# A change to a kernel

A Trainium2 kernel in raw Bass. Each change is traced through the code before it is run; then its result is given, and at the end why.

## The inputs

From the reference program:

~~~python
D_MODEL = 2048
BATCH = 1
SEQ = 256
DEPTH = 1
DEC_BATCH = 8
DEC_SEQ = 1
PAST_LEN = 2048
PAGE_SIZE = 128
D_MIX = D_MODEL
W_LRU = D_MIX // 2
W_SSD = D_MIX - W_LRU
LRU_HEADS = 16
LRU_BLOCK = W_LRU // LRU_HEADS
LRU_C = 8.0
SSD_HEAD_DIM = 64
SSD_HEADS = W_SSD // SSD_HEAD_DIM
SSD_GROUPS = 2
SSD_HPG = SSD_HEADS // SSD_GROUPS
SSD_STATE = 128
SSD_CHUNK = 128
CONV_W = 4
SSD_CONV_DIM = W_SSD + 2 * SSD_GROUPS * SSD_STATE
IN_COLS = 2 * W_LRU + W_SSD + SSD_CONV_DIM + SSD_HEADS
D_FF = 5632
N_MOD = 9
EPS = 1e-6
kernel_name = "hymba_style_rglru_ssd_macaron_decoder_step"
~~~

The reference program's inputs, by name, type and shape:

~~~text
x_prompt: float32 [1, 256, 2048]
x_sample: float32 [8, 1, 2048]
c_prompt: float32 [1, 2048]
c_sample: float32 [8, 2048]
state_lru_h: float32 [1, 8, 1024]
state_lru_conv: float32 [1, 8, 3, 1024]
state_ssm: float32 [1, 8, 16, 64, 128]
state_ssd_conv: float32 [1, 8, 3, 1536]
w_ada: float32 [1, 2048, 18432]
b_ada: float32 [1, 18432]
g_ffn1: float32 [1, 2048]
w_up1: float32 [1, 2048, 11264]
w_down1: float32 [1, 5632, 2048]
g_mix: float32 [1, 2048]
w_in: float32 [1, 2048, 4624]
lru_conv_w: float32 [1, 4, 1024]
lru_conv_b: float32 [1, 1024]
lru_wa: float32 [1, 16, 64, 64]
lru_ba: float32 [1, 1024]
lru_wi: float32 [1, 16, 64, 64]
lru_bi: float32 [1, 1024]
lru_lambda: float32 [1, 1024]
ssd_conv_w: float32 [1, 4, 1536]
ssd_conv_b: float32 [1, 1536]
ssd_dt_bias: float32 [1, 16]
ssd_A_log: float32 [1, 16]
ssd_D: float32 [1, 16]
ssd_norm_g: float32 [1, 1024]
w_out: float32 [1, 2048, 2048]
g_ffn2: float32 [1, 2048]
w_up2: float32 [1, 2048, 11264]
w_down2: float32 [1, 5632, 2048]
w_ada_f: float32 [2048, 4096]
b_ada_f: float32 [4096]
g_final: float32 [2048]
~~~

## The kernel

This version passes the check below. Parts that the changes do not touch are left out, as marked.

~~~python
from contextlib import ExitStack
import concourse.bass as bass
from concourse import mybir
F32 = mybir.dt.float32
F32R = mybir.dt.float32r
ALU = mybir.AluOpType
ACT = mybir.ActivationFunctionType
AX_X = mybir.AxisListType.X
P = 128
D = 2048
KD = D // P
NT = 256
NB = 8
COLS = NT + NB
FF = 5632
KF = FF // P
NCHUNK = 2
KC = KF // NCHUNK
UPS = KC // 2
QS = KD // 4
UNITS = QS * UPS
DNS = KD // 2
W = 1024
KW = W // P
# ... lines 25 to 28 left out
KX = CONV_C // P
IN_COLS = 2 * W + W + CONV_C + NHEAD
EPS = 1e-6
PAIR = 256
# ... lines 33 to 36 left out
SH1, SC1, G1, SH2, SC2, G2, SH3, SC3, G3, SHF, SCF = range(11)
S_FF1 = 0
S_XBC = S_FF1 + NCHUNK * (UPS + DNS)
# ... lines 40 to 44 left out
S_END = S_FF2 + NCHUNK * (UPS + DNS)
# ... lines 46 to 89 left out
        self.eng, self.sem, self.n = eng, sem, 0
# ... lines 91 to 96 left out
    def link(self, ins):
        self.add(ins)
        self.wait()
def build(nc, ins, outs):
    with ExitStack() as ctx:
        def sb(name, shape, dt=F32):
            return ctx.enter_context(nc.sbuf_tensor(name, shape, dt))
        def sem(name):
            return ctx.enter_context(nc.semaphore(name))
# ... lines 106 to 112 left out
        mods = sb("mods", [P, 11, KD, 9])
        gain = sb("gain", [P, KD, 9])
        ident = sb("ident", [P, P])
        tri = sb("tri", [P, P])
        ones = sb("ones", [P, P])
        cT = sb("cT", [P, KD, 32])
        eps = sb("eps", [P, 1])
        rstd = sb("rstd", [P, COLS])
        sumsq = sb("sumsq", [P, 2, COLS])
        part = sb("part", [P, 2, COLS])
        part2 = sb("part2", [P, 2, COLS])
        samp = sb("samp", [P, KD, NB])
        silu_g = sb("silu_g", [P, 2, COLS])
        ntile = sb("ntile", [P, 4, NT])
# ... lines 127 to 132 left out
        def layout(entries):
            at, made = base, []
            for name, shape, dt in entries:
                made.append(nc.alloc_sbuf_tensor_at(name, shape, dt, offset=at))
                size = 4
                for n in shape[1:]:
                    size *= n
                at += -(-size // 32) * 32
            assert at <= base + room, (entries[0][0], at - base, room)
            return made
        ada, act_hi, act_lo = layout([
            ("ada", [P, 4, D], F32), ("act_hi", [P, KC, COLS], F32R), ("act_lo", [P, KC, COLS], F32R)])
        ada_sum = outcol[:, 0:512]
        _, first, rowbuf = layout([
            ("ada_s", [P, 4, D], F32), ("first", [P, 4, D], F32), ("rowbuf", [P, E_TILES, P], F32)])
        xrows = raw[:, 2:4, :]
        latebuf = mods[:, 5:11, :, :].rearrange("p a k r -> p (a k r)")[
# ... lines 150 to 157 stand in the diff
            ("xbc", [P, KX, COLS], F32),
            ("out_l", [P, KW, COLS], F32),
            ("cin", [P, 2, 2, CPAD], F32), ("cfull", [P, 2, COUT], F32),
            ("cval", [P, 2, COLS], F32),
            ("xdt", [P, W], F32), ("xdec", [P, W], F32), ("btok", [P, 2, P], F32),
# ... lines 163 to 171 left out
            ("dts_f", [P, KW, NB], F32), ("dcs_f", [P, KW, NB], F32), ("xsdt", [P, KW, NB], F32),
# ... lines 173 to 182 left out
        main = ctx.enter_context(nc.psum_tensor("main", [P, 4, 512], F32))
        b4, b5, b6, b7 = (ctx.enter_context(nc.psum_tensor(f"b{n}", [P, 512], F32))
# ... lines 185 to 191 left out
        drained = [sem("drained_even"), sem("drained_odd")]
        ada_used, ada_copied = sem("ada_used"), sem("ada_copied")
        ada_turned, mod_ready = sem("ada_turned"), sem("mod_ready")
# ... lines 195 to 200 left out
        sumsq_ready, sumsq_spread, std_ready = sem("sumsq_ready"), sem("sumsq_spread"), sem("std_ready")
        aff_ready, hhi_ready, h_ready = sem("aff_ready"), sem("hhi_ready"), sem("h_ready")
# ... lines 203 to 215 left out
            sem(n) for n in ("gate_made", "gate_taken", "decay_tanh", "decay_ready", "sqrt_ready",
                             "hl_ready", "out_l_ready", "ix_ready"))
        col_spread, spread_done = sem("col_spread"), sem("spread_done")
        st_in = [sem(f"st_in{i}") for i in range(4)]
        st_out = [sem(f"st_out{i}") for i in range(4)]
# ... lines 221 to 228 stand in the diff
        w_in = ins["w_in"][0].rearrange("(k p) n -> p k n", p=P)
        w_out = ins["w_out"][0].rearrange("(k p) n -> p k n", p=P)
        w_ada = ins["w_ada"][0].rearrange("(k p) n -> p k n", p=P)
        w_ada_f = ins["w_ada_f"].rearrange("(k p) n -> p k n", p=P)
        ssm_in = ins["state_ssm"][0].rearrange("b (t q) p n -> t (q p) b n", q=2)
# ... lines 234 to 241 left out
        g_of = {n: smallcol(n, KD) for n in ("g_ffn1", "g_mix", "g_ffn2", "g_final")}
        plan = []
        def ffn_plan(f, s, e, o):
            for c in range(NCHUNK):
                if (f, c) == (0, 0):
                    s, e, o = s + UPS, e + UNITS, o + UNITS
                else:
                    plan.append(("up", s, UPS, 1, e, o, (f, c)))
                    s, e, o = s + UPS, e + UPS, o + UPS
                plan.append(("down", s, DNS // 2, 2, e, o, (f, c)))
                s, e, o = s + DNS, e + DNS // 2, o + DNS // 2
            return s, e, o
        s, e, o = ffn_plan(0, 0, 0, 0)
        assert s == S_XBC
        plan.append(("xbc", S_XBC, 1, 1, e, o, 0))
        plan.append(("dt", S_DT, 1, 1, e + 1, o + 1, None))
        e, o = e + 2, o + 1
        for what, n, at in (("xbc", KX // 4 - 1, S_DT + 1), ("lru", S_Z - S_LRU, S_LRU),
                            ("z", S_OUT - S_Z, S_Z), ("out", S_FF2 - S_OUT, S_OUT)):
            for t in range(n):
                plan.append((what, at + t, 1, 1, e, o, t + (what == "xbc")))
# ... lines 263 to 268 stand in the diff
            for n, count in enumerate(counts):
                per_step[at + n] = count
        step_of = [0] * 8 + [n // 4 for n in range(40)]
        products_at, vec_ends = {}, {}
        for s in sorted(per_step):
# ... lines 274 to 291 left out
            stream_landed.append(slot_landed[n % 4])
        E_DT = [g[4] for g in plan if g[0] == "dt"][0]
        XBC_AT = [(g[1], g[4], g[5]) for g in plan if g[0] == "xbc"]
        Z_AT = [(g[1], g[4], g[5]) for g in plan if g[0] == "z"]
        XL_AT = [(g[1], g[4]) for g in plan if g[0] == "lru"]
# ... lines 297 to 304 stand in the diff
            for i in range(seg[2]):
                yield i, i == seg[2] - 1
        def at_step(seg, i, k):
            kind, s0_, _, per, e0, o0, _ = seg
            s = i * per + (s0_ + k)
            if kind == "down":
                return s, i * (per // 2) + (e0 + (k + 1) // 2), i * (per // 2) + (o0 + k // 2), k % 2
            return s, i * per + (e0 + k), i * per + (o0 + k), 0
        def last_kind(n):
            return PIECE_KIND[plan[n + 1][0]] if n + 1 < len(plan) else None
        def differs(n):
            return last_kind(n) != PIECE_KIND[plan[n][0]]
        def unit_source(seg, i, k, j):
            kind, _, _, per, _, _, what = seg
# ... lines 319 to 347 left out
        def windows(r):
            return cin[:, r, :, SAMP0:SAMP0 + NB * CW].rearrange("p j (b w) -> p j b w", w=CW)
# ... lines 350 to 353 left out
        def cin_filled(idx):
            _, par, before = pair_of_conv(idx)
            return drained[par], before + 1
        def conv_params(idx, j):
            if idx < 6:
                t = 2 * idx + j
                return (lambda w: smallcol("ssd_conv_w", 1, w * KX + t)), smallcol("ssd_conv_b", 1, t)
            t = 2 * (idx - 6) + j
            return (lambda w: smallcol("lru_conv_w", 1, w * KW + t)), smallcol("lru_conv_b", 1, t)
        def row_copies(eng, copies, landed):
# ... lines 364 to 369 stand in the diff
        FIRST_PIECES = {0: (0,), 3: (1, 2, 3)}
        LATE_COPIES = [c for c in ROW_COPIES if c[2] >= E_TILES]
        def unit_pieces(u):
            for v in (2 * u + 3, 2 * u + 4):
                if v > 3:
                    yield (v // 8, v % 8, "full") if v < 2 * UNITS else (UPS, v - 2 * UNITS, "down")
        block = ctx.enter_context(nc.Block())
        @block.sync
        def _(sp):
            def ada_load(a):
                vec, k = divmod(a, KD)
                sp.wait_ge(ada_used, a - 3)
                if vec >= SHF:
                    src = w_ada_f[:, k, (vec - SHF) * D:(vec - SHF + 1) * D]
                else:
                    src = w_ada[:, k, vec * D:(vec + 1) * D]
                sp.dma_start(ada[:, k % 4, :], src).then_inc(ada_landed[k % 4], 16)
            row_copies(sp, [c for c in ROW_COPIES if c[2] < C_TILES], c_rows)
            for i in range(8):
                for v in range(2):
                    sp.dma_start(quarter_slot(i)[:, v], quarter_columns(0, i, v)).then_inc(
                        (ada_landed, first_landed)[i // 4][i % 4], 16)
            for u in range(UNITS):
                if u == 2:
                    sp.wait_ge(rows_turned, 2 + KD // 2)
                n = u - 4
                if 0 <= n < 40:
                    sp.wait_ge(ada_used, n + (5 if n >= 4 else 1))
                    q, i = stream(n)
                    if q is None:
                        sp.dma_start(ada[:, n % 4, :], w_ada[:, i, G1 * D:(G1 + 1) * D]).then_inc(ada_landed[n % 4], 16)
                    else:
                        for v in range(2):
                            sp.dma_start(quarter_slot(n % 4)[:, v], quarter_columns(q, i, v)).then_inc(ada_landed[n % 4], 16)
                if u >= 4:
                    sp.wait_ge(lo_done, 2 * u - 6)
                for g, src in enumerate(quarter_unit(u)):
                    dst = raw[:, u % 4, g * PIECE:(g + 1) * PIECE].rearrange("p (k n) -> p k n", k=4)
                    sp.dma_start(dst, src).then_inc((w_landed, u_landed)[g][u % 4], 16)
# ... lines 409 to 411 left out
            for n, seg in enumerate(plan):
                kind, s_first, _, per, _, _, what = seg
                for i, _ in turns(seg):
                    for k in range(per):
                        s = at_step(seg, i, k)[0]
                        for j in range(4):
                            sp.wait_ge(lo_done, s * 8 + (2 * j - 6))
# ... lines 419 to 421 left out
                            sp.dma_start(dst, unit_source(seg, i, k, j)).then_inc(w_landed[j], 16)
                            if j == 2:
                                for a in loads_at.get(s, ()):
                                    if a == G3 * KD:
                                        sp.wait_ge(h_ready, 3 * KD)
# ... lines 427 to 437 stand in the diff
                sp.wait_ge(st_out[i], 16 * 4)
            sp.wait_ge(stored, 16 * (len(OUT_COPIES) + 1 + 5))
        @block.gpsimd
        def _(pool):
            ch = Chain(pool, pool_chain)
            ch.link(pool.memset(ident[:, :], 0.0))
            ch.link(pool.affine_select(out=ident[:, :], in_=ident[:, :], compare_op=ALU.not_equal,
                                       fill=1.0, base=0, pattern=[[-1, P]], channel_multiplier=1))
            ch.link(pool.memset(ones[:, :], 1.0))
            pool.memset(eps[:, :], EPS)
            pool.memset(cT[:, :, :], 0.0)
            pool.affine_select(out=tri[:, :], in_=ones[:, :], compare_op=ALU.is_ge, fill=0.0,
                               base=0, pattern=[[1, P]], channel_multiplier=-1).then_inc(consts_ready, 1)
            pool.wait_ge(piece_used, 8 * S_XBC)
# ... lines 452 to 455 left out
            def history(idx):
                name, t, kk = ("state_ssd_conv", 2 * idx, KX) if idx < 6 else \
# ... lines 458 to 465 left out
            def capture(idx):
                kk, t, a, b = (KX, 2 * idx, "ssd_conv_prompt", "ssd_conv_sample") if idx < 6 else \
# ... lines 468 to 514 left out
        def _(act):
            ch = Chain(act, act_chain)
            A = nc.scalar.activation
            def hi_piece(s, m, kind):
# ... lines 519 to 522 left out
                A(split_view(w_hi, m, kind), raw_piece(m, kind), ACT.Copy).then_inc(hi_done, 1)
# ... lines 524 to 531 left out
            def ada_copy(vec):
                act.wait_ge(ada_used, vec * KD + KD)
                A(ada_sum[:, :], (b7 if vec == G1 else b4)[:, :], ACT.Copy).then_inc(ada_copied, 1)
            def quarter_copy(q):
                act.wait_ge(ada_used, 8 + UPS * q if q == 0 else 8 + UPS * (q - 1) + 8)
                A(ada_sum[:, 0:PAIR], b4[:, 0:PAIR], ACT.Copy).then_inc(ada_copied, 1)
            def quarter_hi(q, inserts):
                ks = slice(4 * q, 4 * q + 4)
                act.wait_ge(aff_ready, 5 * q + 1)
                A(h_hi[:, ks, NT:COLS], samp[:, ks, :], ACT.Copy).then_inc(hhi_ready, 1)
                for kk in range(4):
                    act.wait_ge(aff_ready, 5 * q + 2 + kk)
                    A(h_hi[:, 4 * q + kk, 0:NT], ntile[:, kk, :], ACT.Identity,
                      bias=mods[:, SH1, 4 * q + kk, 0:1]).then_inc(hhi_ready, 1)
                    for m in inserts.get(kk, ()):
                        hi_piece(0, m, "full")
            def norm_std(n, width):
                act.wait_ge(sumsq_spread, n)
                A(rstd[:, :], b6[:, 0:COLS], ACT.Sqrt, bias=eps[:, 0:1], scale=1.0 / width).then_inc(std_ready, 1)
            def norm_hi(shift, a0, s, inserts):
                act.wait_ge(aff_ready, a0 + 1)
                A(h_hi[:, :, NT:COLS], samp[:, :, :], ACT.Copy).then_inc(hhi_ready, 1)
                for k in range(KD):
                    act.wait_ge(aff_ready, a0 + 2 + k)
                    A(h_hi[:, k, 0:NT], ntile[:, k % 4, :], ACT.Identity,
                      bias=mods[:, shift, k, 0:1]).then_inc(hhi_ready, 1)
# ... lines 558 to 565 left out
            for b in range(KD // 2):
# ... lines 567 to 570 left out
                A((part, part2)[b % 2][:, :, :], x[:, 2 * b:2 * b + 2, :], ACT.Square).then_inc(square_made, 1)
# ... lines 572 to 574 left out
            def conv_first(idx):
# ... lines 576 to 589 left out
                for j in range(2):
                    w, b = conv_params(idx, j)
                    A(cfull[:, j, :], cin[:, r, j, 0:COUT], ACT.Identity, bias=b,
                      scale=w(0)).then_inc(conv0_ready, 1)
# ... lines 594 to 601 left out
            def gate_tanh(t):
# ... lines 603 to 605 left out
                for gt, bank in ((0, b4), (1, b7)):
                    A(th[:, gt, t % 2, :], bank[:, 0:COLS], ACT.Tanh, bias=half_b[:, gt, t:t + 1],
                      scale=0.5).then_inc(gate_taken, 1)
# ... lines 609 to 623 left out
            def act_tasks(kind, t, j):
# ... lines 625 to 635 left out
                if kind == "xbc":
# ... lines 637 to 648 left out
                    if u == 9:
# ... lines 650 to 652 left out
                        A(sp4[0:NB, 0:NHEAD], dA[0:NB, 2, :], ACT.Exp).then_inc(decl_ready, 1)
                if kind in ("lru", "z"):
# ... lines 655 to 661 left out
                    if r == 2:
                        for g in range(2):
                            act.wait_ge(st_made, 1)
                            A(s0t[:, g * 512:(g + 1) * 512], (b5, b6)[g][:, :], ACT.Copy).then_inc(st_placed, 1)
                    if r == 3:
                        act.wait_ge(st_made, 2)
                        for g in range(2):
                            A(s0[:, 4 * g:4 * g + 4, :], (b5, b6)[g][:, :].rearrange("p (t n) -> p t n", n=P),
                              ACT.Copy).then_inc(st_placed, 1)
# ... lines 671 to 674 left out
                if kind == "lru":
# ... lines 676 to 679 left out
                    if j == 3:
# ... lines 681 to 683 left out
                        for h in range(2):
                            by = lam2[:, 1, 2 * t + h:2 * t + h + 1]
                            A(aa[:, h, :], th[:, 0, h, :], ACT.Exp, bias=by, scale=by).then_inc(decay_ready, 1)
                        for h in range(2):
                            by = lam2[:, 0, 2 * t + h:2 * t + h + 1]
                            act.wait_ge(decay_ready, 2 * t + h + 1)
                            A(th[:, 0, h, :], th[:, 0, h, :], ACT.Tanh, bias=by, scale=by).then_inc(decay_tanh, 1)
                        act.wait_ge(decay_tanh, 2 * (t + 1))
                        A(th[:, 0, :, :], th[:, 0, :, :], ACT.Sqrt, scale=0.25).then_inc(sqrt_ready, 1)
                if (kind == "lru" and j == 0 and t) or (kind == "z" and u == 0):
# ... lines 694 to 697 left out
                    A(gel[:, :, :], main[:, 2:4, 0:COLS], ACT.Gelu_apprx_tanh).then_inc(drained[1], 1)
                if kind == "lru" and j < 2:
                    spread_copy(2 * t + j, (spread_b, spread_c)[j][:, :, :])
                if kind == "z" and u == 7:
                    act.wait_ge(piece_used, 8 * S_OUT - 2)
                    for k in range(4):
                        A(h_hi[:, k, :], out_l[:, k, :], ACT.Copy).then_inc(hhi_ready, 1)
                if kind == "z" and u in Z_SLOTS:
# ... lines 706 to 711 left out
                    A(silu_g[:, :, :], main[:, 2 * par:2 * par + 2, 0:COLS], ACT.Tanh, scale=0.5).then_inc(z_tanh, 1)
                if kind == "z" and u == 7:
                    norm_std(3, W)
                    for k in range(4, KW):
                        A(h_hi[:, k, :], out_l[:, k, :], ACT.Copy).then_inc(hhi_ready, 1)
                    act.wait_ge(piece_used, 8 * S_OUT)
                    for k in range(KW):
                        act.wait_ge(aff_ready, N2 + k + 1)
                        A(h_hi[:, KW + k, :], xbc[:, k, :], ACT.Copy).then_inc(hhi_ready, 1)
                if kind == "out":
                    if u == 2:
                        act.wait_ge(out_turned, 2)
                        A(outrow[:, 0:4, :], b5[:, :].rearrange("p (a n) -> p a n", n=P), ACT.Copy)
                        A(outrow[:, 4, :], b6[:, 0:P], ACT.Copy).then_inc(out_rows_ready, 1)
# ... lines 726 to 737 left out
            for u in range(UNITS):
# ... lines 739 to 746 left out
                if q == 0:
                    act.wait_ge(piece_used, 2 * u + 1)
                    A(acc_g[:, two, :], main[:, 0:2, 0:COLS], ACT.Copy).then_inc(drained[0], 1)
                    act.wait_ge(piece_used, 2 * u + 2)
                    A(acc_u[:, two, :], main[:, 2:4, 0:COLS], ACT.Copy).then_inc(drained[1], 1)
# ... lines 752 to 759 left out
                if q == QS - 1:
                    act.wait_ge(drained[0], u + 1)
                    act.wait_ge(act_ready, pair)
                    A(silu_g[:, :, :], acc_g[:, two, :], ACT.Silu).then_inc(silu_made, 1)
            for n, seg in enumerate(plan):
                kind, s_first, count, per, _, _, what = seg
                nxt = last_kind(n)
                for i, last in turns(seg):
                    for k in range(per):
                        s, e_, o_, par = at_step(seg, i, k)
                        follows = nxt if last and k == per - 1 else PIECE_KIND[kind]
                        for j in range(4):
                            pieces_ahead(s, j, PIECE_KIND[kind], follows)
                            if kind == "up" and j == 1:
                                act.wait_ge(piece_used, s * 8 + 4)
                                act.wait_ge(drained[1], o_)
                                A(silu_g[:, :, :], main[:, 0:2, 0:COLS], ACT.Silu).then_inc(drained[0], 1)
                            if j == 1 and s in vec_ends:
# ... lines 778 to 802 stand in the diff
            TT, TS, STT = dve.tensor_tensor, dve.tensor_scalar, dve.scalar_tensor_tensor
            def lo_piece(s, m, kind):
                v = s * 8 + m
                dve.wait_ge(hi_done, v + 1)
                TT(split_view(w_lo, m, kind), raw_piece(m, kind),
                   split_view(w_hi, m, kind).bitcast(F32), ALU.subtract).then_inc(lo_done, 1)
            def pieces_ahead(s, j, kind, nxt):
                for m in (2 * j + 3, 2 * j + 4):
                    if m == 3 and s in NORM_STEPS:
                        continue
                    if m == 10 and s + 1 in NORM_STEPS:
                        continue
                    if m < 8:
                        lo_piece(s, m, kind)
                    elif nxt is not None:
                        lo_piece(s + 1, m - 8, nxt)
            def mod_place(vec):
                dve.wait_ge(ada_turned, vec + 3)
                src = (b7 if vec == G1 else b4)[:, :].rearrange("p (q j r) -> p q j r", q=4, j=4)[:, :, :, 0:9]
                dst = mods[:, vec:vec + 1, :, :].rearrange("p a (j q) r -> p (a q) j r", q=4)
                bias = smallcol("b_ada", KD, vec * KD).rearrange(
# ... lines 824 to 826 left out
                ins_.then_inc(mod_ready, 1)
            def quarter_place(q):
                dve.wait_ge(ada_turned, q + 1)
                src = b4[:, 0:PAIR].rearrange("p (c v h r) -> p c v h r", c=2, v=2, h=2)
                for v in range(2):
                    for c in range(2):
                        k = slice(4 * q + c, 4 * q + c + 3, 2)
                        bias = smallcol("b_ada", KD, v * KD)[:, k].unsqueeze(2).to_broadcast([P, 2, 9])
                        ins_ = TT(mods[:, v, k, :], src[:, c, v, :, 0:9], bias, ALU.add)
                ins_.then_inc(mod_ready, 1)
            def quarter_gain(q):
                ks = slice(4 * q, 4 * q + 4)
                dve.wait_ge(mod_ready, q + 1)
# ... lines 840 to 844 left out
                TT(samp[:, ks, :], samp[:, ks, :], mods[:, SH1, ks, 1:9], ALU.add).then_inc(aff_ready, 1)
            def quarter_aff(q):
                if q:
                    dve.wait_ge(h_ready, 4 * q)
                for kk in range(4):
                    k = 4 * q + kk
                    STT(ntile[:, kk, :], x[:, k, 0:NT], gain[:, k, 0:1], rstd[:, 0:NT],
                        ALU.mult, ALU.mult).then_inc(aff_ready, 1)
            def quarter_lo(q, inserts):
                ks = slice(4 * q, 4 * q + 4)
                dve.wait_ge(hhi_ready, 5 * q + 1)
                TT(h_lo[:, ks, NT:COLS], samp[:, ks, :], h_hi[:, ks, NT:COLS].bitcast(F32), ALU.subtract)
                for kk in range(4):
                    k = 4 * q + kk
                    dve.wait_ge(hhi_ready, 5 * q + 2 + kk)
# ... lines 860 to 863 left out
            def make_gain(vec, name):
                dve.wait_ge(mod_ready, vec + 3)
                ch.link(STT(gain[:, :, :], mods[:, vec, :, :], 1.0,
                            g_of[name].unsqueeze(2).to_broadcast([P, KD, 9]), ALU.add, ALU.mult))
            def make_gate(vec, factor):
                dve.wait_ge(mod_ready, vec + 3)
                ch.link(TS(mods[:, vec, :, :], mods[:, vec, :, :], factor, None, ALU.mult))
            def norm_samples():
                ch.link(TT(samp[:, :, :], x[:, :, NT:COLS],
                           rstd[:, NT:COLS].unsqueeze(1).to_broadcast([P, KD, NB]), ALU.mult))
                ch.link(TT(samp[:, :, :], samp[:, :, :], gain[:, :, 1:9], ALU.mult))
            def norm(n, shift, a0, h0, s, inserts):
                dve.wait_ge(std_ready, n)
                ch.link(dve.reciprocal(rstd[:, :], rstd[:, :]))
                norm_samples()
                TT(samp[:, :, :], samp[:, :, :], mods[:, shift, :, 1:9], ALU.add).then_inc(aff_ready, 1)
                def lo(k):
                    dve.wait_ge(hhi_ready, a0 + 2 + k)
                    STT(h_lo[:, k, 0:NT], ntile[:, k % 4, :], mods[:, shift, k, 0:1],
                        h_hi[:, k, 0:NT].bitcast(F32), ALU.add, ALU.subtract).then_inc(h_ready, 1)
                for k in range(KD):
                    if k >= 4:
                        dve.wait_ge(h_ready, h0 + k - 3)
                    STT(ntile[:, k % 4, :], x[:, k, 0:NT], gain[:, k, 0:1], rstd[:, 0:NT],
                        ALU.mult, ALU.mult).then_inc(aff_ready, 1)
                    if k == 1:
                        dve.wait_ge(hhi_ready, a0 + 1)
                        TT(h_lo[:, :, NT:COLS], samp[:, :, :], h_hi[:, :, NT:COLS].bitcast(F32), ALU.subtract)
                    if k >= 1:
                        lo(k - 1)
                    if k in inserts:
                        lo_piece(s, inserts[k], "full")
                lo(KD - 1)
            def add_branch(vec, s, par, before, n0, squares):
                dve.wait_ge(piece_used, s)
                ps = main[:, 2 * par:2 * par + 2, :]
                for h in range(2):
                    xt = x[:, n0 + h:n0 + h + 1, 0:NT]
                    STT(xt, ps[:, h:h + 1, 0:NT], mods[:, vec, n0 + h:n0 + h + 1, 0:1].rearrange("p a b -> p (a b)"),
                        xt, ALU.mult, ALU.add)
                xs = x[:, n0:n0 + 2, :]
                TT(part[:, :, NT:COLS], ps[:, :, NT:COLS], mods[:, vec, n0:n0 + 2, 1:9],
                   ALU.mult).then_inc(drained[par], 1)
                dve.wait_ge(drained[par], before + 1)
                ch.link(TT(xs[:, :, NT:COLS], xs[:, :, NT:COLS], part[:, :, NT:COLS], ALU.add))
# ... lines 909 to 914 stand in the diff
                if b == 0:
                    ins_ = dve.tensor_copy(small[:, 0:C_TILES * P], bank[:, 0:C_TILES * P])
                elif b == 1:
                    ins_ = dve.tensor_copy(small[:, C_TILES * P:E_TILES * P], bank[:, 0:(E_TILES - C_TILES) * P])
                elif b < 2 + KD // 2:
# ... lines 920 to 927 left out
            def add_square(b):
                dve.wait_ge(square_made, b + 1)
                ins_ = TT(sumsq[:, :, :], sumsq[:, :, :], (part, part2)[b % 2][:, :, :], ALU.add)
                ins_.then_inc(sumsq_ready if b == KD // 2 - 1 else square_added, 1)
# ... lines 932 to 944 left out
            dve.wait_ge(std_ready, 1)
# ... lines 946 to 957 left out
            def conv_tile(idx, j, marks, w):
                tap, _ = conv_params(idx, j)
# ... lines 960 to 964 left out
            def conv_last(idx, j, marks):
                tap, _ = conv_params(idx, j)
# ... lines 967 to 990 left out
            def prep(c):
# ... lines 992 to 1001 left out
                TT(xdec[:, :].rearrange("p (h n) -> p h n", n=64), xdt[:, :].rearrange("p (h n) -> p h n", n=64),
                   decl[:, c, :].unsqueeze(2).to_broadcast([P, NHEAD, 64]), ALU.mult).then_inc(prep_done, 1)
# ... lines 1004 to 1010 left out
            def item_m(k):
# ... lines 1012 to 1017 left out
                TT(dmat[:, k % 2, :, :], dmat[:, k % 2, :, :],
                   cbm[:, g, :].unsqueeze(1).to_broadcast([P, 2, P]), ALU.mult).then_inc(m_ready, 1)
            def item_y(k):
# ... lines 1021 to 1023 left out
                STT(v, v, dfeat[:, t:t + 1], b6[:, 0:P], ALU.mult, ALU.add).then_inc(y_placed, 1)
            def sum_item(n):
# ... lines 1026 to 1028 left out
                dve.tensor_reduce(samp[:, 4 * g + i, 4 * half:4 * half + 4], prod[n % 2], AX_X, ALU.add).then_inc(st_sum, 1)
            def dve_tasks(kind, t, j, s, o_, e_):
# ... lines 1031 to 1033 left out
                if kind == "xbc":
                    if j in (1, 3) and u != 3:
                        conv_taps(2 * t + j // 2)
                    if u == 4:
# ... lines 1038 to 1044 left out
                        STT(sp2[:, :], spt[:, :], -1.0, spt[:, :], ALU.mult, ALU.max).then_inc(abs_ready, 1)
# ... lines 1046 to 1113 left out
                if (kind == "lru" and t) or kind == "z":
# ... lines 1115 to 1127 left out
                    if j == 1 and (kind == "lru" or t == 0):
                        dve.wait_ge(hl_ready, q + 1)
                        dve.wait_ge(drained[1], DRAIN_GL + q + 1)
# ... lines 1131 to 1133 left out
                if kind == "lru" and j == 3:
                    dve.wait_ge(gate_taken, 4 * (t + 1))
                    STT(th[:, 1, :, :], th[:, 1, :, :], 1.0, cval[:, :, :], ALU.add, ALU.mult).then_inc(ix_ready, 1)
                def out_l_lo(k):
                    dve.wait_ge(hhi_ready, N2 + k + 1)
# ... lines 1139 to 1142 left out
                if kind == "z" and u in Z_SLOTS:
                    p_ = Z_SLOTS.index(u)
                    par = p_ % 2
                    if p_ == 0:
                        dve.wait_ge(sumsq_spread, 2)
                        ch.link(dve.memset(sumsq[:, :, :], 0.0))
                    dve.wait_ge(z_tanh, p_ + 1)
                    STT(silu_g[:, :, :], silu_g[:, :, :], 1.0, main[:, 2 * par:2 * par + 2, 0:COLS],
                        ALU.add, ALU.mult).then_inc(drained[par], 1)
                    dve.wait_ge(drained[par], Z_AT[p_ // 2][1 + par] + 1)
# ... lines 1153 to 1155 left out
                    STT(v, v, 0.5, silu_g[:, :, 0:NT], ALU.mult, ALU.mult).then_inc(sz_ready, 1)
# ... lines 1157 to 1159 left out
                if kind == "z" and u == 7:
# ... lines 1161 to 1166 left out
                    dve.tensor_reduce(sumsq[:, 0, NT:COLS], samp[:, 0:KW, :].rearrange("p t b -> p b t"),
                                      AX_X, ALU.add).then_inc(sumsq_ready, 1)
                    dve.wait_ge(std_ready, 3)
# ... lines 1170 to 1173 left out
                    for k in range(KW + 1):
                        if k < KW:
                            STT(xbc[:, k, :], xbc[:, k, :], smallcol("ssd_norm_g", 1, k), rstd[:, :],
                                ALU.mult, ALU.mult).then_inc(aff_ready, 1)
                        if k:
                            dve.wait_ge(hhi_ready, N2 + KW + k)
                            TT(h_lo[:, KW + k - 1, :], xbc[:, k - 1, :], h_hi[:, KW + k - 1, :].bitcast(F32),
                               ALU.subtract).then_inc(h_ready, 1)
                    dve.wait_ge(mod_ready, G2 + 3)
# ... lines 1183 to 1186 left out
                if kind == "out" and u == 15:
                    dve.memset(part2[:, 0, 0:1], 0.0).then_inc(sumsq_ready, 1)
# ... lines 1189 to 1192 left out
            for u in range(UNITS):
# ... lines 1194 to 1197 left out
                if q:
                    dve.wait_ge(piece_used, 2 * u + 1)
                    TT(acc_g[:, two, :], acc_g[:, two, :], main[:, 0:2, 0:COLS], ALU.add).then_inc(drained[0], 1)
# ... lines 1201 to 1210 left out
                if q:
                    dve.wait_ge(piece_used, 2 * u + 2)
                    TT(acc_u[:, two, :], acc_u[:, two, :], main[:, 2:4, 0:COLS], ALU.add).then_inc(drained[1], 1)
                if q == QS - 1:
                    dve.wait_ge(drained[1], u + 1)
                    dve.wait_ge(silu_made, pair + 1)
                    ch.link(TT(part[:, :, :], silu_g[:, :, :], acc_u[:, two, :], ALU.mult))
                    ch.link(TS(act_hi[:, two, :], part[:, :, :], 1.0, None, ALU.mult))
                    TT(act_lo[:, two, :], part[:, :, :], act_hi[:, two, :].bitcast(F32),
                       ALU.subtract).then_inc(act_ready, 1)
            for n, seg in enumerate(plan):
                kind, s_first, count, per, _, _, what = seg
                nxt = last_kind(n)
                squares = kind == "down" and what[1] == NCHUNK - 1
                if kind == "down" and what[1] == 0:
# ... lines 1226 to 1231 stand in the diff
                    for i in range(4):
                        dve.wait_ge(st_out[i], 16 * 4)
                    dve.wait_ge(stored, 16 * (len(OUT_COPIES) + 1))
                for i, last in turns(seg):
                    for k in range(per):
                        s, e_, o_, par = at_step(seg, i, k)
                        follows = nxt if last and k == per - 1 else PIECE_KIND[kind]
                        for j in range(4):
# ... lines 1240 to 1242 left out
                            if kind == "up" and j == 3:
                                f, c = what
                                pair, done = i, i + NCHUNK * UPS * f + UPS * c
                                dve.wait_ge(piece_used, s * 8 + 8)
                                dve.wait_ge(drained[0], e_ + 1)
                                dve.wait_ge(act_ready, done)
                                TT(part[:, :, :], silu_g[:, :, :], main[:, 2:4, 0:COLS],
                                   ALU.mult).then_inc(drained[1], 1)
                                dve.wait_ge(drained[1], o_ + 1)
                                hi = act_hi[:, 2 * pair:2 * pair + 2, :]
                                ch.link(TS(hi, part[:, :, :], 1.0, None, ALU.mult))
                                TT(act_lo[:, 2 * pair:2 * pair + 2, :], part[:, :, :], hi.bitcast(F32),
                                   ALU.subtract).then_inc(act_ready, 1)
                            if kind == "down" and j == 3:
                                n0 = 2 * (i * per + k)
# ... lines 1258 to 1288 stand in the diff
            def turn(out, src):
                return nc.tensor.transpose(out, src, ident[:, :])
            def turn_part(out, src, rows=P):
                return MM(out, src, ident[0:rows, 0:rows], start=True, stop=True)
            def ada_product(a):
                vec, k = divmod(a, KD)
                pe.wait_ge(ada_landed[k % 4], slot_landed[k % 4] + 16 * ((vec - 3) * 4 + k // 4 + 1))
                if k == 0:
                    pe.wait_ge(mod_ready, vec + 2)
                for j in range(4):
                    last = MM(b4[32 * j:32 * j + 32, :], cT[:, k, :], ada[:, k % 4, j * 512:(j + 1) * 512],
                              start=k == 0, stop=k == KD - 1, tile_position=(0, 32 * j))
                last.then_inc(ada_used, 1)
            def quarter_product(q, i, slot):
                if i == 0:
                    pe.wait_ge(*((mod_ready, q) if q else (c_ready, 1)))
# ... lines 1305 to 1320 left out
            def ada_turn(vec):
                pe.wait_ge(ada_copied, vec + 3)
# ... lines 1323 to 1330 left out
            def sumsq_total(n):
                pe.wait_ge(sumsq_ready, n)
                MM(b6[:, 0:COLS], ones[:, :], sumsq[:, 0, :], start=True, stop=False)
                MM(b6[:, 0:COLS], ones[:, :], sumsq[:, 1, :], start=False, stop=True).then_inc(sumsq_spread, 1)
            def piece(s, m, kind, par, h_base=None, act_base=None, before=None, in_act=False):
                pe.wait_ge(lo_done, s * 8 + (m + 1))
                if before:
                    pe.wait_ge(drained[par], before)
# ... lines 1339 to 1342 left out
                for kk in range(PIECES[kind][m]):
# ... lines 1344 to 1349 left out
                    for half in range(wide // P):
                        cols = slice(kk * wide + half * P, kk * wide + half * P + P)
# ... lines 1352 to 1357 left out
            def rows_batch(b):
# ... lines 1359 to 1377 left out
                else:
                    pe.wait_ge(late_rows, LATE_ROWS)
                    pe.wait_ge(std_ready, 1)
# ... lines 1381 to 1400 left out
            def unit_piece(u, g):
# ... lines 1402 to 1404 left out
                if u:
                    pe.wait_ge(drained[g], u)
                for kk in range(4):
# ... lines 1408 to 1410 left out
                    for half in range(2):
                        cols = slice(kk * PAIR + half * P, kk * PAIR + half * P + P)
# ... lines 1413 to 1487 left out
            def gates(t):
# ... lines 1489 to 1499 left out
                MM(b7[:, 0:COLS], gates_w[:, 1, t, :], cval[:, t % 2, :], start=True, stop=True).then_inc(gate_made, 1)
            def pe_tasks(kind, t, j, e_):
                u = 4 * t + j
                if kind == "xbc":
                    if u == 4:
                        pe.wait_ge(drained[0], E_DT + 1)
                        pe.wait_ge(std_ready, 2)
                        turn(b6[:, 0:P], dtq[:, 0:P])
                        turn(b6[:, P:2 * P], dtq[:, P:2 * P])
                        turn_part(b6[0:NB, 2 * P:3 * P], dtq[:, 2 * P:2 * P + NB]).then_inc(dt_turned, 1)
                    if u == 7:
# ... lines 1511 to 1513 left out
                        MM(b7[:, 32:64], ones[:, :], both, start=True, stop=True).then_inc(cs_spread, 1)
                    if u == 10:
                        pe.wait_ge(dexp_ready, 1)
                        MM(b6[:, 0:2 * P].rearrange("p (a n) -> p a n", a=2), ones[0:NB, :],
                           sumsq[0:NB, :, 0:P], start=True, stop=True).then_inc(samp_spread, 1)
# ... lines 1519 to 1543 left out
                if kind == "out" and u == 1:
                    pe.wait_ge(captured, 10)
                    pe.wait_ge(h_captured, 4)
                    for tile in range(OUT_TILES):
                        bank = (b5, b6)[tile // 4]
                        if tile == 4:
                            pe.wait_ge(std_ready, 3)
# ... lines 1551 to 1568 left out
            for n, seg in enumerate(plan):
                kind, s_first, count, per, _, _, what = seg
# ... lines 1571 to 1580 left out
                for i, last in turns(seg):
                    for k in range(per):
                        s, e_, o_, par = at_step(seg, i, k)
                        for j in range(4):
# ... lines 1585 to 1587 left out
                            for m in (2 * j, 2 * j + 1):
                                if kind == "out" and what == 0 and m == 1:
                                    pe.wait_ge(y_placed, 16)
                                    sumsq_total(3)
                                if pk == "full":
                                    par_m, first = m // 4, m % 4 == 0
                                else:
                                    par_m, first = par, m == 0
                                piece(s, m, pk, par_m, h_base if m < 4 else None,
                                      act_base, (e_, o_)[par_m] if first else None, kind == "down")
                            if j == 2 and s in vec_ends:
# ... lines 1599 to 1615 stand in the diff
        "lru_conv_b", "lru_wa", "lru_ba", "lru_wi", "lru_bi", "lru_lambda", "ssd_conv_w", "ssd_conv_b",
        "ssd_dt_bias", "ssd_A_log", "ssd_D", "ssd_norm_g", "w_out", "g_ffn2", "w_up2", "w_down2",
        "w_ada_f", "b_ada_f", "g_final"]
_OUTS = [("y_prompt", (1, NT, D)), ("y_sample", (NB, 1, D)), ("lru_h_prompt", (1, 1, W)),
         ("lru_conv_prompt", (1, 1, CW - 1, W)), ("ssm_prompt", (1, 1, NHEAD, 64, NSTATE)),
         ("ssd_conv_prompt", (1, 1, CW - 1, CONV_C)), ("lru_h_sample", (1, NB, W)),
         ("lru_conv_sample", (1, NB, CW - 1, W)), ("ssm_sample", (1, NB, NHEAD, 64, NSTATE)),
         ("ssd_conv_sample", (1, NB, CW - 1, CONV_C))]
# ... lines 1624 to 1639 left out
~~~

## The check

Each version is built for the chip and then run in the instruction-level simulator with its race detector on. The run must end, and the outputs must be finite and agree with the reference within bounds. A version can fail by a data race, a semaphore race, a deadlock, NaN or inf, wrong values, a read of memory that it has not written, or a refusal by the build. The simulator fills memory that was never written with NaN and refuses most reads of bytes that still belong to an earlier tile. The race detector takes semaphore waits and drains, with what follows from them, as order. Queue order serves between TensorE's matmuls and transposes, except in the row-tile case below; on another engine it does not order a compute instruction's write after an earlier compute instruction's read, whatever the distance. It also counts as data races, when nothing orders them, two engines on one PSUM bank and 32-partition quadrant, reads included; two matmuls from different row tiles of one tiling mode into one bank and quadrant; and two Pool instructions in which different Q7 cores both read or both write the same 16 partitions, the cores being counted from each operand's start partition. A wait on an engine's compute instruction covers its earlier compute instructions. Most reads of SBUF or PSUM bytes last written under another tensor's name are refused, padding included.

## Change 1, to the kernel above

~~~diff
--- before.py
+++ after.py
@@ -150,8 +150,8 @@
             :, 0:(ROW_TILES - E_TILES) * P].rearrange("p (t n) -> p t n", n=P)
         _, acc_g, acc_u = layout([
             ("ada_a", [P, 4, D], F32), ("acc_g", [P, KC, COLS], F32), ("acc_u", [P, KC, COLS], F32)])
-        _, yrows, ysrow = layout([
-            ("ada_e", [P, 4, D], F32), ("yrows", [P, 2, D], F32), ("ysrow", [P, P], F32)])
+        shift_row, yrows, ysrow = layout([
+            ("shift_row", [P, D], F32), ("yrows", [P, 2, D], F32), ("ysrow", [P, P], F32)])
         (xbc, out_l, cin, cfull, cval, xdt, xdec, btok, cbm, s0, s0t, state, spread_b, spread_c,
          gates_w, th, rec, dA, spt, sp2, sp3, sp4, lam2, half_b, exp_a, cst, decl, tot, cdf, dfeat,
          dts_f, dcs_f, xsdt, zs) = layout([
@@ -221,8 +221,8 @@
         st_new, st_prod, st_sum = sem("st_new"), sem("st_prod"), sem("st_sum")
         z_tanh, sz_ready = sem("z_tanh"), sem("sz_ready")
         out_turned, out_rows_ready, stored = sem("out_turned"), sem("out_rows_ready"), sem("stored")
-        y_turned = sem("y_turned")
-        y_rows_even, y_rows_odd = sem("y_rows_even"), sem("y_rows_odd")
+        y_turned, y_ready, ys_made, ys_ready = sem("y_turned"), sem("y_ready"), sem("ys_made"), sem("ys_ready")
+        scaled, shift_made, shift_copied = sem("scaled"), sem("shift_made"), sem("shift_copied")
         h_captured, xdt_ready = sem("h_captured"), sem("xdt_ready")
         w_up = [ins[n][0].rearrange("(k p) n -> p k n", p=P) for n in ("w_up1", "w_up2")]
         w_down = [ins[n][0].rearrange("(k p) n -> p k n", p=P) for n in ("w_down1", "w_down2")]
@@ -263,6 +263,7 @@
                 e, o = e + 1, o + 1
         s, e, o = ffn_plan(1, S_FF2, e, o)
         assert s == S_END
+        LAST_E, LAST_O = e, o
         per_step = {}
         for at, counts in ((UPS, (3, 3, 3, 3, 2, 2, 2, 2)), (UPS + DNS, (4,) * UPS), (2 * UPS + DNS, (2,) * DNS),
                            (S_FF2, (2,) * 8), (S_FF2 + UPS, (2,) * DNS), (S_FF2 + UPS + DNS, (2,) * 8)):
@@ -297,8 +298,8 @@
         DRAIN_GL = [g[5] for g in plan if g[0] == "lru"][0]
         N1 = QS * 5
         N2 = N1 + KD + 1
-        AFF_FINAL = N2 + KW + (KD + 1) + 1
-        HHI_FINAL = N2 + 2 * KW + (KD + 1)
+        S_LAST = S_END - DNS
+        GROUPS = [(g, c) for g in range(4) for c in range(2)]
         PIECE_KIND = {"up": "full", "down": "down", "dt": "dt", "xbc": "full", "lru": "full",
                       "z": "full", "out": "full"}
         def turns(seg):
@@ -364,6 +365,8 @@
             for name, r, tile, at, m in copies:
                 dst = rowbuf[at:at + m, tile, :] if tile < E_TILES else latebuf[at:at + m, tile - E_TILES, :]
                 eng.dma_start(dst, rows_of(name)[r:r + m, :]).then_inc(landed, 16)
+        def y_bank(n):
+            return b4[:, :] if n % 5 == 2 else main[:, (0, 1, None, 2, 3)[n % 5], :]
         def item_place(n):
             q, i = n // 4, n % 4
             return 4 * (q // 2) + i, slice(4 * (q % 2), 4 * (q % 2) + 4)
@@ -427,11 +430,10 @@
                                         sp.wait_ge(stored, 16 * (len(OUT_COPIES) + 1))
                                     ada_load(a)
             for q in range(4):
-                sp.wait_ge(y_rows_even, q + 1)
-                sp.wait_ge(y_rows_odd, q + 1)
+                sp.wait_ge(y_ready, 2 * q + 2)
                 sp.dma_start(outs["y_prompt"][0].rearrange("(c p) n -> p c n", p=P)[:, :, q * 512:(q + 1) * 512],
                              yrows[:, :, q * 512:(q + 1) * 512]).then_inc(stored, 16)
-            sp.wait_ge(y_rows_even, 5)
+            sp.wait_ge(ys_ready, 1)
             sp.dma_start(outs["y_sample"].rearrange("b s (t p) -> (b s t) p", p=P),
                          ysrow[:, :]).then_inc(stored, 16)
             for i in range(4):
@@ -778,25 +780,18 @@
                                 ada_copy(vec_ends[s])
                             if kind not in ("up", "down"):
                                 act_tasks(kind, what or 0, j)
+                            if j == 3 and S_LAST <= s < S_LAST + 4:
+                                g = s - S_LAST
+                                act.wait_ge(shift_made, g + 1)
+                                A(shift_row[:, g * 512:(g + 1) * 512], b5[:, :], ACT.Copy).then_inc(shift_copied, 1)
                 if kind == "down" and what[0] == 0 and what[1] == 1 and plan[n + 1][0] == "xbc":
                     hi_piece(S_XBC, 3, "full")
                     norm_std(2, D)
                     norm_hi(SH2, N1, S_XBC, {})
-            norm_std(5, D)
-            for q in range(KW + 2):
-                for k in (2 * q, 2 * q + 1):
-                    if k < KD:
-                        act.wait_ge(aff_ready, AFF_FINAL + k + 1)
-                        A(ntile[:, k % 4, :], ntile[:, k % 4, :], ACT.Identity,
-                          bias=mods[:, SHF, k, 0:1]).then_inc(hhi_ready, 1)
-                q -= 2
-                if q < 0 or q % 2:
-                    continue
-                act.wait_ge(y_turned, q + 1)
-                A(yrows[:, :, q * PAIR:(q + 1) * PAIR],
-                  main[:, q % 4, :].rearrange("p (c n) -> p c n", c=2), ACT.Copy).then_inc(y_rows_even, 1)
-            act.wait_ge(y_turned, KW + 1)
-            A(ysrow[:, :], b7[:, 0:P], ACT.Copy).then_inc(y_rows_even, 1)
+            act.wait_ge(sumsq_spread, 5)
+            A(rstd[:, 0:2 + NB], b6[:, 0:2 + NB], ACT.Sqrt, bias=eps[:, 0:1], scale=1.0 / D).then_inc(std_ready, 1)
+            act.wait_ge(y_turned, len(GROUPS) + 1)
+            A(ysrow[:, :], b7[:, 0:P], ACT.Copy).then_inc(ys_ready, 1)
         @block.vector
         def _(dve):
             ch = Chain(dve, dve_chain)
@@ -909,6 +904,13 @@
                 if squares:
                     ch.link(TT(part2[:, :, :], xs, xs, ALU.mult))
                     ch.link(TT(sumsq[:, :, :], sumsq[:, :, :], part2[:, :, :], ALU.add))
+                if vec == G3 and squares:
+                    if n0 == KD - 2:
+                        dve.memset(part2[:, 0, 0:1], 0.0).then_inc(sumsq_ready, 1)
+                    for h in range(2):
+                        v = x[:, n0 + h, 0:NT]
+                        last = TS(v, v, gain[:, n0 + h, 0:1], None, ALU.mult)
+                    last.then_inc(scaled, 1)
             def place(b):
                 bank = (b5, b6)[b % 2]
                 dve.wait_ge(rows_turned, b + 1)
@@ -1226,6 +1228,8 @@
                     make_gate(G1 if what[0] == 0 else G3, 0.5)
                 if squares and (n == 0 or plan[n - 1][0] == "up"):
                     ch.link(dve.memset(sumsq[:, :, :], 0.0))
+                    if what[0] == 1:
+                        make_gain(SCF, "g_final")
                 if kind == "down":
                     dve.wait_ge(act_ready, NCHUNK * UPS * what[0] + UPS * (what[1] + 1))
                 if kind == "up" and what == (1, 0):
@@ -1258,31 +1262,26 @@
                                 add_branch((G1, G3)[what[0]], s * 8 + 8, par, (e_, o_)[par], n0, squares)
                             if kind not in ("up", "down"):
                                 dve_tasks(kind, what or 0, j, s, o_, e_)
-                if kind == "down" and squares and (n + 1 == len(plan) or plan[n + 1][0] != "down"):
+                if kind == "down" and squares and what[0] == 0:
                     dve.memset(part2[:, 0, 0:1], 0.0).then_inc(sumsq_ready, 1)
-                    if what[0] == 0:
-                        lo_piece(S_XBC, 2, "full")
-                        lo_piece(S_XBC, 3, "full")
-                        make_gain(SC2, "g_mix")
-                        norm(2, SH2, N1, KD, S_XBC, {})
-            make_gain(SCF, "g_final")
+                    lo_piece(S_XBC, 2, "full")
+                    lo_piece(S_XBC, 3, "full")
+                    make_gain(SC2, "g_mix")
+                    norm(2, SH2, N1, KD, S_XBC, {})
+            ch.link(TT(samp[:, :, :], x[:, :, NT:COLS], gain[:, :, 1:9], ALU.mult))
             dve.wait_ge(std_ready, 5)
-            ch.link(dve.reciprocal(rstd[:, :], rstd[:, :]))
-            norm_samples()
-            ysamp = part[:, 0, 0:P].rearrange("p (b k) -> p k b", k=KD)
-            TT(ysamp, samp[:, :, :], mods[:, SHF, :, 1:9], ALU.add).then_inc(aff_ready, 1)
-            def y_odd(q):
-                dve.wait_ge(y_turned, q + 1)
-                dve.tensor_copy(yrows[:, :, q * PAIR:(q + 1) * PAIR],
-                                main[:, q % 4, :].rearrange("p (c n) -> p c n", c=2)).then_inc(y_rows_odd, 1)
-            for k in range(KD):
-                if k >= 4:
-                    dve.wait_ge(y_turned, (k - 4) // 2 + 1)
-                STT(ntile[:, k % 4, :], x[:, k, 0:NT], gain[:, k, 0:1], rstd[:, 0:NT],
-                    ALU.mult, ALU.mult).then_inc(aff_ready, 1)
-                if k % 4 == 2 and k >= 6:
-                    y_odd(k // 2 - 2)
-            y_odd(7)
+            ch.link(dve.reciprocal(rstd[:, 0:2 + NB], rstd[:, 0:2 + NB]))
+            dve.wait_ge(shift_copied, 4)
+            for n, (g, c) in enumerate(GROUPS):
+                dve.wait_ge(y_turned, n + 1)
+                cols = slice(g * 512, (g + 1) * 512)
+                STT(yrows[:, c, cols], y_bank(n), rstd[:, c:c + 1], shift_row[:, cols],
+                    ALU.mult, ALU.add).then_inc(y_ready, 1)
+                if n == 1:
+                    ch.link(TT(samp[:, :, :], samp[:, :, :],
+                               rstd[:, 2:2 + NB].unsqueeze(1).to_broadcast([P, KD, NB]), ALU.mult))
+                    ysamp = part[:, 0, 0:P].rearrange("p (b k) -> p k b", k=KD)
+                    TT(ysamp, samp[:, :, :], mods[:, SHF, :, 1:9], ALU.add).then_inc(ys_made, 1)
         @block.tensor
         def _(pe):
             MM = nc.tensor.matmul
@@ -1599,17 +1598,43 @@
                                 ada_turn(vec_ends[s])
                             if kind not in ("up", "down"):
                                 pe_tasks(kind, what or 0, j, e_)
-                if kind == "down" and what[1] == NCHUNK - 1 and (n + 1 == len(plan) or plan[n + 1][0] != "down"):
-                    sumsq_total(2 if what[0] == 0 else 5)
-            for q in range(KW):
-                pe.wait_ge(hhi_ready, HHI_FINAL + 2 * q + 2)
-                if q >= 4:
-                    pe.wait_ge((y_rows_even, y_rows_odd)[q % 2], (q - 4) // 2 + 1)
-                for kk in range(2):
-                    for c in range(2):
-                        last = turn(main[:, q % 4, c * NT + kk * P:c * NT + (kk + 1) * P],
-                                    ntile[:, (2 * q + kk) % 4, c * P:(c + 1) * P])
+                            if j == 2 and S_LAST <= s < S_LAST + 4:
+                                g = s - S_LAST
+                                pe.wait_ge(mod_ready, SHF + 3)
+                                if g:
+                                    pe.wait_ge(shift_copied, g)
+                                for i in range(4):
+                                    last_mm = MM(b5[:, i * P:(i + 1) * P], mods[:, SHF, 4 * g + i, 0:1].to_broadcast([P, P]),
+                                                 ident[:, :], start=True, stop=True)
+                                last_mm.then_inc(shift_made, 1)
+                if kind == "down" and what == (0, NCHUNK - 1):
+                    sumsq_total(2)
+            def y_group(n):
+                g, c = GROUPS[n]
+                pe.wait_ge(scaled, 2 * g + 2)
+                if n in (0, 1):
+                    pe.wait_ge(drained[0], LAST_E)
+                if n == 2:
+                    pe.wait_ge(mod_ready, SCF + 3)
+                if n in (3, 4):
+                    pe.wait_ge(drained[1], LAST_O)
+                if n >= 5:
+                    pe.wait_ge(y_ready, n - 4)
+                for i in range(4):
+                    last = turn(y_bank(n)[:, i * P:(i + 1) * P], x[:, 4 * g + i, c * P:(c + 1) * P])
                 last.then_inc(y_turned, 1)
+            for n in range(3):
+                y_group(n)
+            pe.wait_ge(sumsq_ready, 5)
+            for c in range(2):
+                for h in range(2):
+                    MM(b6[:, c:c + 1], sumsq[:, h, c * P:(c + 1) * P], ones[:, 0:1], start=h == 0, stop=h == 1)
+            for h in range(2):
+                last = MM(b6[:, 2:2 + NB], ones[:, :], sumsq[:, h, NT:COLS], start=h == 0, stop=h == 1)
+            last.then_inc(sumsq_spread, 1)
+            for n in range(3, len(GROUPS)):
+                y_group(n)
+            pe.wait_ge(ys_made, 1)
             turn(b7[:, 0:P], part[:, 0, 0:P]).then_inc(y_turned, 1)
 _INS = ["x_prompt", "x_sample", "c_prompt", "c_sample", "state_lru_h", "state_lru_conv", "state_ssm",
         "state_ssd_conv", "w_ada", "b_ada", "g_ffn1", "w_up1", "w_down1", "g_mix", "w_in", "lru_conv_w",
~~~

### Trace

1. Hunks in order.
 - Layout: `ada_e` (4·D) becomes `shift_row` [P,D]; `yrows` and `ysrow` move to lower offsets.
 - Semaphores: `y_rows_even/odd` go; `y_ready`, `ys_made`, `ys_ready`, `scaled`, `shift_made`, `shift_copied` come.
 - Constants: `LAST_E`, `LAST_O`, `S_LAST`, `GROUPS`; `AFF_FINAL`, `HHI_FINAL` go.
 - `y_bank(n)`: main 0, main 1, b4, main 2, main 3, cyclic.
 - SP: output waits use `y_ready` and `ys_ready`.
 - ACT: four b5 copies into `shift_row`, a 10-column Sqrt from b6, the final `ysrow` copy.
 - DVE `add_branch`: last memset on `sumsq_ready`, scaling of x by `gain`.
 - DVE segment start and tail: early `make_gain(SCF)`, samp work, eight STTs into `yrows`.
 - PE: shift matmuls into b5, `y_group`, token sums into b6, final turn into b7.

2. Sizes. KF=44, KC=22, UPS=11, DNS=8. `S_LAST` = S_FF2+30, the first of eight steps of the last down segment. The second FF2 up segment covers S_FF2+19 to S_FF2+29.

3. Do the new buffers sit on live `ada` slots? `ada` is 32768 bytes from `base`, 8192 per slot. `shift_row` is slot 0, `yrows` (16384 bytes) slots 1 and 2, `ysrow` slot 3. The `per_step` counts are 20+44+16+16+16+16 = 128 products, vectors 3 to 10. The last sixteen (SCF) fall on steps S_FF2+19 to +26, before S_LAST. ACT writes `shift_row` after `act.wait_ge(shift_made, g + 1)`, a PE increment after all ada products in PE's queue, and each product waited for its DMA on `ada_landed`. DVE writes `yrows` after `y_turned`, later still on PE, and ACT writes `ysrow` after `y_turned` 9. Each read of the three finds its own bytes already written under their own names. The old overlap with `act_hi` is gone.

4. Shift values. `MM(b5[:, i*P:(i+1)*P], mods[:, SHF, 4 * g + i, 0:1].to_broadcast([P, P]), ident[:, :])` gives out[m,n] = sum over p of mods[p]·ident[p,n] = mods[n] on every row: the shift of feature n of tile 4g+i, 128 columns wide. Four tiles fill 512 fp32, one bank. Each has `start=True` on disjoint columns; the Trainium skill's PSUM page says `first_mm` clears bits and not data, so nothing is lost where nothing accumulates. The stationary operand has a column step of 0; SBUF fp32 with partitions from dim 0. Legal on the stated rules.
 Writer: `mod_place(9)` brings `mod_ready` to 12 (four quarters, then one per vector from G1: vec+3). PE waits `SHF + 3` = 12.

5. Can the b5 exchange stall? At g=0 PE, after pieces 4 and 5 of step S_LAST, increments `shift_made` to 1; ACT at j=3 waits for 1. PE's pieces 4 and 5 need hi pieces that ACT made at j=0 and j=1 (m = 2j+3, 2j+4). At g=1 PE waits `shift_copied` 1, done by ACT at the previous step's j=3. At g=3 the values are 4 and 3. No wait points forward. Earlier b5 readers on ACT (`outrow` copies) precede hi pieces that reach PE through `lo_done`. No printed line uses b5 in FF2 otherwise.

6. Early gain. `make_gain(SCF, "g_final")` waits `mod_ready` 13, which DVE itself raises in `mod_place(10)`. Does that come first in DVE's queue? The lines computing `vec_ends` and calling `mod_place` are left out. The products end at S_FF2+26 and the up segment runs to +29, so the margin is three steps; `make_gate(G3)` at S_FF2+11, after products ending at S_FF2+7, has the same margin. Nothing printed puts it later. Earlier reads of `gain` by the second FFN's norm raised `aff_ready`, which ACT answered by `hhi_ready`, on which DVE waited: the overwrite is ordered.

7. Scaling of x. In `add_branch`, the sample add, the square and the `sumsq` add are linked, so the reads of `xs` have finished before `TS(v, v, gain[...])` writes. The squares use unscaled x, as RMS needs. At n0=14 the memset of `part2` follows the linked read and raises `sumsq_ready` to 5 (first norm 1, second 2, z 3, out 4). It comes before the last TS, but the totals read only `sumsq`. `scaled` reaches 8; one increment covers both tiles. The old end-of-segment memset is now restricted to `what[0] == 0`, so no sixth increment.

8. `y_group`. Group (g,c) reads tiles 4g..4g+3 and waits `scaled` 2g+2: 2, 4, 6, 8 for n0 up to 2, 6, 10, 14. Correct.
 Banks: n=0,1 wait `drained[0] >= LAST_E`. The last even step has i=3, k=0, e_=e0+3, so it reaches e0+4 = `LAST_E`. Odd: o0+3 then o0+4 = `LAST_O`, waited for at n=3; n=4 follows in the queue. n=2 uses b4 after `mod_ready` 13, past the last DVE read of b4. n=5 waits `y_ready` 1 (reader of main 0), n=6 2 (main 1), n=7 3 (b4). While n=0,1 write banks 0 and 1, DVE may still read banks 2 and 3: different banks.

9. Row statistics. `MM(b6[:, c:c + 1], sumsq[:, h, c*P:(c+1)*P], ones[:, 0:1])` gives per-token sums down the partitions, h=0 start, h=1 accumulate. The groups are sequential, so a later `start` clears bits only of finished columns. Columns 2 to 9 get the sample sums on all partitions. `sumsq_spread` becomes 5. ACT then writes `rstd[:, 0:10]`; DVE's older reads of `rstd` precede `sumsq_ready` 5, which PE waited for. `std_ready` 5 releases DVE's linked reciprocal.
 Cycle check: PE needs only `sumsq_ready` before these matmuls; n=5 alone needs `y_ready`, which needs `std_ready`. ACT waits on `shift_made` earlier, already met. No cycle.

10. The output formula. `STT(yrows[:, c, cols], y_bank(n), rstd[:, c:c + 1], shift_row[:, cols], mult, add)`: transposed x·gain, times token rstd, plus shift. One PSUM input, one SBUF input, fp32, 512 columns: legal. `shift_copied` 4 is waited for first. SP waits `y_ready` 2q+2: with c inner in `GROUPS`, 2 covers both c of q=0, 8 both of q=3.

11. Samples. `samp` = x·gain, linked; x's sample columns are not scaled in place, so the gain enters once. The n=1 branch multiplies by `rstd[:, 2:10]`, linked, then adds the shift into `part`, raising `ys_made`. `part` was last read in linked DVE work. PE waits `ys_made` and turns into b7; `y_turned` 9 releases ACT, `ys_ready` 1 releases SP. `stored` still gains 4+1 = 5.

12. Removed waits. ACT's final `ntile` pass, `aff_ready` and `hhi_ready` ends and both `y_rows` semaphores go on both sides. Printed code holds no remaining use.

13. Weighing. No fault survives. The riskiest new accesses are the `shift_row`/`yrows` writes over old `ada` slots, closed by `shift_made` and `y_turned` after the last products; and the PE write of main banks at the tail, closed by `LAST_E`/`LAST_O`. The remaining doubt is the step-0 stationary operand in the builder and the unseen placement of `mod_place(10)`. The forecast is a pass.

Verdict before the run: it passes the check (chance of passing: 87 in 100).

### Result

The version deadlocked.

~~~text
DeadlockException: Deadlock detected!
simulate(): machine quiescent with 18 timeline(s) still parked — deadlock:
  core 0 I-1198: parked on SemWait { wait: SyncWait { sync_type: semaphore, id: 117, ant_name: Some("lo_done"), wait_mode: sem_ge_imm, wait_value: Some(670), wait_reg: None }, receive_overhead_ns: 0 }
  core 0 I-25011: parked on SemWait { wait: SyncWait { sync_type: semaphore, id: 117, ant_name: Some("lo_done"), wait_mode: sem_ge_imm, wait_value: Some(713), wait_reg: None }, receive_overhead_ns: 12 }
  core 0 I-26171: parked on SemWait { wait: SyncWait { sync_type: semaphore, id: 96, ant_name: Some("barrier_Pool_Activation_PE_DVE_SP_gather"), wait_mode: sem_ge_imm, wait_value: Some(4), wait_reg: None }, receive_overhead_ns: 8 }
  core 0 I-4342: parked on SemWait { wait: SyncWait { sync_type: semaphore, id: 118, ant_name: Some("piece_used"), wait_mode: sem_ge_imm, wait_value: Some(665), wait_reg: None }, receive_overhead_ns: 8 }
  core 0 I-7581: parked on SemWait { wait: SyncWait { sync_type: semaphore, id: 116, ant_name: Some("hi_done"), wait_mode: sem_ge_imm, wait_value: Some(669), wait_reg: None }, receive_overhead_ns: 7 }
[cut]
~~~

## Trying a fix

The cut message parks one timeline on `lo_done` 713, which fits only `piece`'s `s * 8 + (m + 1)` with s = 89, m = 0. The others stand near step 83: `piece_used` 665, `hi_done` 669, and `lo_done` 670, SP's bound at s = 84, j = 2. PE skipped six steps. Its new `for i in range(4)` reuses the `i` of `for i, last in turns(seg)`. At step 82 (i = 0, k = 0) it leaves i = 3, so `at_step` for k = 1 gives 3*2 + 82 + 1 = 89, not 83. ACT likely needs a piece of step 83 before refilling a weight slot, which PE never uses. A repair must keep the segment's index; renaming the inner one does. `y_group`'s `i` is local, and the other printed new loops clobber no live index.

~~~diff
--- before.py
+++ after.py
@@ -1604,6 +1604,6 @@
                                 if g:
                                     pe.wait_ge(shift_copied, g)
-                                for i in range(4):
-                                    last_mm = MM(b5[:, i * P:(i + 1) * P], mods[:, SHF, 4 * g + i, 0:1].to_broadcast([P, P]),
+                                for tile in range(4):
+                                    last_mm = MM(b5[:, tile * P:(tile + 1) * P], mods[:, SHF, 4 * g + tile, 0:1].to_broadcast([P, P]),
                                                  ident[:, :], start=True, stop=True)
                                 last_mm.then_inc(shift_made, 1)
~~~

With `i` intact PE runs steps 82 to 89 in order, so `lo_done`, `hi_done` and `piece_used` advance together again. The four `shift_made` and `shift_copied` exchanges then occur at steps 82 to 85, each met by work already queued. No count or buffer changes. The failing run never reached the tail, so a race or wrong value there could still show, in the b6 sums or the reused `ada` slots; the waits read consistent, and a pass is likely. Chance of passing: 88 in 100.

The patched version passed the check.

The run confirms the cure: renaming the inner index to `tile` lets PE walk steps 82 to 89 in order, and the check, tail included, passes (not run on a chip). The patch adds no wait and gives up nothing of the change. That ACT needs a piece of step 83 before it refills a weight slot rests on left-out lines, which is why the try says "likely". The try's "The others stand near step 83" holds for three of the other four printed timelines; the fourth waits on a barrier.

## Why change 1 failed

Python's scoping, read from the code, decides: a `for` opens no scope, so a loop variable keeps its last value for every later read in the same function until it is bound again. Before the change, the printed inner `i` loops sat in helper functions or outside the `turns(seg)` loops. A chip would hang as well: the waits are in the emitted program, and the Trainium skill's page "Debugging Trainium Hangs" lists unsatisfiable waits as a cause (not run).

The trace in hindsight. Step 5 went wrong. It took g = 0, 1, 2, 3 as given ("At g=3 the values are 4 and 3") without calling `at_step` for the trip after `for i in range(4):` had run. Step 4 had read that same loop for its arithmetic alone. Quoting `for i, last in turns(seg):` and `at_step(seg, i, k)` beside it shows the shared name.

By hand, PE's steps would come out as 82, 89, 84, 89, 86, 87, 88, 89. Steps 83 and 85, hence g=1 and g=3, never occur on PE, while ACT still waits for them. So "No wait points forward" is false, and steps 9 and 13 fall with it: "No cycle" and "No fault survives" assumed that PE reached its tail, and step 9's "already met" assumed that PE raised `shift_made` to 4. Step 9's "n=5 alone needs `y_ready`" is also wrong as written, without bearing on the fault: `if n >= 5:` makes n=6 and n=7 wait for it too, as step 8 has it. The address, bank and `sumsq_ready` counts in steps 3, 7 and 8 hold for the intended step order, which the patched version restores.

To carry over. When a change adds a loop or an assignment inside an unrolled builder loop, check whether its variable is read again by the enclosing loops before they bind it anew, and run the next inner trip by hand with the value left behind.
